# A change to a kernel

A Trainium2 kernel in Tile for eight cores. Each change is traced through the code before it is run; then its result is given, and at the end why.

## The reference

~~~python
import math
import jax, jax.numpy as jnp
from jax import lax
import numpy as np
D_MODEL = 1024
BATCH = 1
SEQ = 2048
DEPTH = 1
EXPAND = 2
D_MIX = EXPAND * D_MODEL
D_CONV = D_MIX // 2
D_LRU = D_MIX - D_CONV
N_CONV_HEADS = 8
N_LRU_HEADS = 16
LRU_HEAD_DIM = D_LRU // N_LRU_HEADS
SHORT_CONV_WIDTH = 3
LRU_CONV_WIDTH = 4
RG_LRU_C = 8.0
RMS_EPS = 1e-6
IN_COLS = 4 * D_CONV + 2 * D_LRU
kernel_name = "hymba_shortconv_rglru_hybrid"
def rms_norm(x, g):
    xf = x.astype(jnp.float32)
    xf = xf * lax.rsqrt(jnp.mean(xf * xf, axis=-1, keepdims=True) + RMS_EPS)
    return xf.astype(x.dtype) * g
def headwise_rms_norm(y, n_heads, g):
    b, s, d = y.shape
    yh = y.reshape(b, s, n_heads, d // n_heads).astype(jnp.float32)
    yh = yh * lax.rsqrt(jnp.mean(yh * yh, axis=-1, keepdims=True) + RMS_EPS)
    return yh.reshape(b, s, d).astype(y.dtype) * g
def causal_depthwise_conv(u, w):
    k_width = w.shape[0]
    s = u.shape[1]
    up = jnp.pad(u, ((0, 0), (k_width - 1, 0), (0, 0)))
    out = up[:, 0:s, :] * w[0]
    for k in range(1, k_width):
        out = out + up[:, k:k + s, :] * w[k]
    return out
def short_conv_mixer(b_gate, c_gate, x_in, conv_w):
    return b_gate * causal_depthwise_conv(c_gate * x_in, conv_w)
def _lru_combine(left, right):
    a1, b1 = left
    a2, b2 = right
    return a1 * a2, a2 * b1 + b2
def rg_lru_mixer(x_in, conv_w, conv_b, w_a, b_a, w_i, b_i, lam):
    bsz, s, d = x_in.shape
    u = causal_depthwise_conv(x_in, conv_w) + conv_b
    uh = u.reshape(bsz, s, N_LRU_HEADS, LRU_HEAD_DIM)
    r = jax.nn.sigmoid(jnp.einsum('bshd,hde->bshe', uh, w_a).reshape(bsz, s, d) + b_a)
    i = jax.nn.sigmoid(jnp.einsum('bshd,hde->bshe', uh, w_i).reshape(bsz, s, d) + b_i)
    log_a = RG_LRU_C * r.astype(jnp.float32) * jax.nn.log_sigmoid(lam.astype(jnp.float32))
    a = jnp.exp(log_a)
    mult = jnp.sqrt(-jnp.expm1(2.0 * log_a))
    drive = mult * (i * u).astype(jnp.float32)
    _, h = lax.associative_scan(_lru_combine, (a, drive), axis=1)
    return h.astype(x_in.dtype)
def setup_float32(seed: int = 0) -> dict:
    key = jax.random.key(0)
    ks = jax.random.split(key, 16)
    f32 = jnp.float32
    x = jax.random.normal(ks[0], (BATCH, SEQ, D_MODEL), f32)
    ln_g = 1.0 + 0.02 * jax.random.normal(ks[1], (D_MODEL,), f32)
    w_in = jax.random.normal(ks[2], (D_MODEL, IN_COLS), f32) * D_MODEL ** -0.5
    conv_w = jax.random.normal(ks[3], (SHORT_CONV_WIDTH, D_CONV), f32) * SHORT_CONV_WIDTH ** -0.5
    lru_conv_w = jax.random.normal(ks[4], (LRU_CONV_WIDTH, D_LRU), f32) * LRU_CONV_WIDTH ** -0.5
    lru_conv_b = 0.02 * jax.random.normal(ks[5], (D_LRU,), f32)
    w_a = jax.random.normal(ks[6], (N_LRU_HEADS, LRU_HEAD_DIM, LRU_HEAD_DIM), f32) * LRU_HEAD_DIM ** -0.5
    b_a = 0.02 * jax.random.normal(ks[7], (D_LRU,), f32)
    w_i = jax.random.normal(ks[8], (N_LRU_HEADS, LRU_HEAD_DIM, LRU_HEAD_DIM), f32) * LRU_HEAD_DIM ** -0.5
    b_i = 0.02 * jax.random.normal(ks[9], (D_LRU,), f32)
    a_init = jax.random.uniform(ks[10], (D_LRU,), f32, minval=0.9, maxval=0.999)
    lam = jnp.log(a_init) - jnp.log1p(-a_init)
    conv_out_g = 1.0 + 0.02 * jax.random.normal(ks[11], (D_CONV,), f32)
    lru_out_g = 1.0 + 0.02 * jax.random.normal(ks[12], (D_LRU,), f32)
    w_out = jax.random.normal(ks[13], (D_MIX, D_MODEL), f32) * D_MIX ** -0.5
    final_g = 1.0 + 0.02 * jax.random.normal(ks[14], (D_MODEL,), f32)
    return {"x": x, "ln_g": ln_g, "w_in": w_in, "conv_w": conv_w,
            "lru_conv_w": lru_conv_w, "lru_conv_b": lru_conv_b,
            "w_a": w_a, "b_a": b_a, "w_i": w_i, "b_i": b_i, "lam": lam,
            "conv_out_g": conv_out_g, "lru_out_g": lru_out_g,
            "w_out": w_out, "final_g": final_g}
def reference_float32(x, ln_g, w_in, conv_w, lru_conv_w, lru_conv_b, w_a, b_a, w_i, b_i,
              lam, conv_out_g, lru_out_g, w_out, final_g):
    h = x
    for _ in range(DEPTH):
        xn = rms_norm(h, ln_g)
        proj = jnp.einsum('bsd,de->bse', xn, w_in)
        splits = [D_CONV, 2 * D_CONV, 3 * D_CONV, 4 * D_CONV, 4 * D_CONV + D_LRU]
        b_gate, c_gate, x_conv, g_conv, x_lru, g_lru = jnp.split(proj, splits, axis=-1)
        y_conv = short_conv_mixer(b_gate, c_gate, x_conv, conv_w)
        y_conv = headwise_rms_norm(y_conv, N_CONV_HEADS, conv_out_g) * jax.nn.silu(g_conv)
        y_lru = rg_lru_mixer(x_lru, lru_conv_w, lru_conv_b, w_a, b_a, w_i, b_i, lam)
        y_lru = headwise_rms_norm(y_lru, N_LRU_HEADS, lru_out_g) * jax.nn.silu(g_lru)
        y = jnp.concatenate([y_conv, y_lru], axis=-1)
        h = h + jnp.einsum('bse,ed->bsd', y, w_out)
    return rms_norm(h, final_g)
_drawn_inputs = setup_float32
def setup_float32(seed=0):
    import zlib
    import numpy as np
    out = dict(_drawn_inputs(seed))
    spreads = {}
    factors = {'ln_g': 2.87,
     'b_a': 8.0,
     'b_i': 8.0,
     'conv_out_g': 32.34,
     'lru_out_g': 32.691,
     'final_g': 8.26,
     'lru_conv_b': 3.058}
    for name, (base, spread) in spreads.items():
        noise = np.random.default_rng([zlib.crc32(name.encode()), seed]).standard_normal(out[name].shape)
        drawn = base * np.exp(spread * noise) if base else spread * noise
        out[name] = __import__('jax').numpy.asarray(drawn.astype(out[name].dtype))
    for name, factor in factors.items():
        out[name] = (out[name] * factor).astype(out[name].dtype)
    return out
def setup_inputs():
    return {k: jnp.asarray(v).astype(jnp.bfloat16) for k, v in setup_float32(0).items()}
def reference(**inputs):
    out = reference_float32(**{k: v.astype(jnp.float32) for k, v in inputs.items()})
    return jax.tree.map(lambda v: v.astype(jnp.bfloat16), out)
~~~

## The kernel

This version passes the check below.

~~~python
from contextlib import ExitStack
import ml_dtypes
import numpy as np
import concourse.bass as bass
from concourse import mybir
from concourse.libnrt import PhysicalAddress, get_dma_mask_from_physical, logical_to_physical_core_id
ACT = mybir.ActivationFunctionType
ALU = mybir.AluOpType
AX = mybir.AxisListType
BF = mybir.dt.bfloat16
F32 = mybir.dt.float32
NLE = "natural_log_exp_and_others"
SILU = "silu_and_others"
ALL8 = [list(range(8))]
def input_shard_spec():
    return {"x": (None, ("core_a", "core_b", "hbm"), None)}
def constants():
    ca = np.zeros((128, 384), np.float32)
    ca[:, :128] = np.eye(128)
    ca[:, 128:256] = 1.0 / 128
    for h in range(2):
        ca[h * 64:h * 64 + 64, 256 + h * 64:320 + h * 64] = 1.0 / 64
    ct = np.zeros((8, 32), np.float32)
    for r in range(8):
        for i in range(8):
            ct[r, i] = 1.0 if (0 < i < r) else 0.0
            ct[r, 8 + i] = 0.0 if (i < r or i == 0) else 1.0
            ct[r, 16 + i] = 1.0 if i < r else 0.0
            ct[r, 24 + i] = 1.0 if i == r - 1 else 0.0
    return ca.astype(ml_dtypes.bfloat16), ct
def kernel(tc, ins, outs):
    nc = tc.nc
    pe, dve, act, pl, sp = nc.tensor, nc.vector, nc.scalar, nc.gpsimd, nc.sync
    ca, ct = constants()
    ca_d = nc.inline_tensor(ca, name="const_a")
    ct_d = nc.inline_tensor(ct, name="const_t")
    x2 = ins["x"].rearrange("b s d -> (b s) d")
    out2 = outs[0].rearrange("b s d -> (b s) d")
    w_in, w_out = ins["w_in"], ins["w_out"]
    with ExitStack() as st:
        st.enter_context(tc.manual_schedule(engines={mybir.EngineType.PE, mybir.EngineType.Activation, mybir.EngineType.Pool,
                                                    mybir.EngineType.SP}))
        P = st.enter_context(tc.sbuf_pool(name="P", bufs=1))
        R = st.enter_context(tc.sbuf_pool(name="R", bufs=2))
        PS = st.enter_context(tc.psum_pool(name="PS", bufs=6))
        PG = st.enter_context(tc.psum_pool(name="PG", bufs=2))
        def T(name, shape, dt=BF, tag=None):
            return P.tile(shape, dt, name=name, tag=tag or name)
        def psum(name, dt=F32, n=512):
            return PS.tile([128, n], dt, name=name, tag="ps")
        def psg(name):
            return PG.tile([128, 512], F32, name=name, tag="pg")
        xt = [T(f"x{i}", [128, 1024]) for i in range(2)]
        cat = T("cat", [128, 384])
        lgr = T("lgr", [8, 128])
        rows = T("rows", [104, 128])
        sp.dma_start(out=xt[0][:], in_=x2[0:128, :])
        act.dma_start(out=xt[1][:], in_=x2[128:256, :])
        sp.dma_start(out=cat[:], in_=ca_d[:, :])
        act.dma_start(out=lgr[:], in_=ins["ln_g"].rearrange("(j p) -> j p", p=128))
        off = {}
        r0 = 0
        for nm, n in (("lam", 8), ("lru_conv_w", 32), ("lru_conv_b", 8), ("b_a", 8), ("b_i", 8), ("conv_w", 24),
                      ("conv_out_g", 8), ("lru_out_g", 8)):
            src = ins[nm]
            src = src.rearrange("k (j p) -> (k j) p", p=128) if len(src.shape) == 2 else src.rearrange("(j p) -> j p", p=128)
            pl.dma_start(out=rows[r0:r0 + n, :], in_=src)
            off[nm] = r0
            r0 += n
        wgc = T("wgc", [128, 4, 8, 256], tag="big0")
        wxl = T("wxl", [128, 4, 8, 256], tag="big1")
        wgl = T("wgl", [128, 4, 8, 256])
        wc1 = T("wc1", [128, 2, 8, 512])
        wcv = [[T(f"wc{q}{i}", [128, 8, 512]) for i in range(2)] if q != 1 else [wc1[:, 0], wc1[:, 1]] for q in range(3)]
        loads = []
        def after(ins, other):
            tc.add_manual_dep(ins.ins, other.ins.name,
                              mybir.DependencyInfo(mybir.DependencyClass.Sync, mybir.DependencyReason.DATA))
        def big_load(out, in_):
            ins = sp.dma_start(out=out, in_=in_)
            if len(loads) >= 3:
                after(ins, loads[-3])
            loads.append(ins)
        def wload(t, col, n):
            big_load(t, w_in[:, col:col + n].rearrange("(k p) c -> p k c", p=128))
        for p in range(4):
            wload(wgc[:, p], 3072 + 256 * p, 256)
        pid = sp.partition_id()
        tab = T("tab", [128, 32], F32)
        wload(wxl[:, 0], 4096, 256)
        sp.dma_start(out=tab[:], in_=ct_d[bass.ds(pid, 1), :].squeeze(0).partition_broadcast(128))
        wag = T("wag", [128, 8, 128])
        wig = T("wig", [128, 8, 128])
        zz = T("zz", [128, 512], tag="m1")
        dve.memset(zz[:], 0.0)
        dve.memset(wag[:].bitcast(mybir.dt.uint32), 0)
        dve.memset(wig[:].bitcast(mybir.dt.uint32), 0)
        for s in range(2):
            for w, t in (("w_a", wag), ("w_i", wig)):
                sp.dma_start(out=t[s * 64:(s + 1) * 64, :, s * 64:(s + 1) * 64],
                             in_=ins[w].rearrange("(j s) d e -> s d j e", s=2)[s])
        for p in range(1, 4):
            wload(wxl[:, p], 4096 + 256 * p, 256)
        fg = T("fg", [128, 1024])
        for i in range(2):
            for q, col in ((1, 1024), (2, 2048), (0, 0)):
                for c in range(2):
                    wload(wcv[q][i][:, :, 256 * c:256 * c + 256], col + 512 * i + 256 * c, 256)
        for p in range(4):
            wload(wgl[:, p], 5120 + 256 * p, 256)
        woa = T("woa", [128, 2, 4, 1024], tag="big0")
        wo = [woa[:, 0], woa[:, 1]] + [T(f"wo{i}", [128, 4, 1024])[:] for i in (2, 3)]
        def wo_load(i):
            for c in range(2):
                r = i * 512 + c * 256
                big_load(wo[i][:, 2 * c:2 * c + 2, :], w_out[r:r + 256, :].rearrange("(k p) d -> p k d", p=128))
        wo_load(0)
        wo_load(1)
        ident = cat[:, 0:128]
        act.preload_act_table_set(NLE)
        epst = T("epst", [128, 2], F32)
        dve.memset(epst[:, 0:1], 1e-6)
        dve.memset(epst[:, 1:2], 1e-18)
        warm = psg("warm")
        xT = T("xT", [128, 8, 260])
        ss = T("ss", [128, 8], F32)
        scr = T("scr", [128, 1024])
        xn = [T(f"xnn{i}", [128, 1024], tag=f"xn{i}") for i in range(2)]
        lng = T("lng", [128, 8], F32)
        def ln_stats(i):
            act.activation(scr[:, 0:512], xt[i][:, 0:512], ACT.Square, scale=1.0 / 32, accum_out=ss[:, 4 * i:4 * i + 1])
            dve.scalar_tensor_tensor(scr[:, 512:1024], xt[i][:, 512:1024], 1.0 / 1024, xt[i][:, 512:1024],
                                     ALU.mult, ALU.mult, accum_out=ss[:, 4 * i + 1:4 * i + 2])
            dve.tensor_scalar(ss[:, 4 * i + 1:4 * i + 2], ss[:, 4 * i + 1:4 * i + 2], 1e-6, None, ALU.add)
            act.activation(ss[:, 4 * i + 2:4 * i + 3], ss[:, 4 * i:4 * i + 1], ACT.Ln, bias=ss[:, 4 * i + 1:4 * i + 2])
            act.activation(ss[:, 4 * i + 3:4 * i + 4], ss[:, 4 * i + 2:4 * i + 3], ACT.Exp, scale=-0.5)
        tps = {}
        def ln_transpose(i):
            dve.tensor_scalar(xn[i][:], xt[i][:], ss[:, 4 * i + 3:4 * i + 4], None, ALU.mult)
            tp = tps[i] = PS.tile([128, 8, 128], BF, name="tp", tag="ps")
            for k in range(8):
                pe.transpose(tp[:, k, :], xn[i][:, k * 128:(k + 1) * 128], ident)
        def ln_evac(i):
            lo = 4 + i * 128
            tp = tps[i]
            for k0, k1 in ((0, 3), (3, 5)):
                dve.tensor_tensor(xT[:, k0:k1, lo:lo + 128], tp[:, k0:k1],
                                  lng[:, k0:k1].unsqueeze(2).to_broadcast([128, k1 - k0, 128]), ALU.mult)
            for k in (5, 6, 7):
                act.activation(xT[:, k, lo:lo + 128], tp[:, k, :], ACT.Copy, scale=lng[:, k:k + 1])
        def warm_up(n):
            for _ in range(n):
                pe.matmul(warm[:], lhsT=zz[:, 0:128], rhs=zz[:], start=True, stop=True)
        warm_up(9)
        ln_stats(0)
        pl0 = psg("pl0")
        pl0b = pl0[:].bitcast(BF)
        pe.transpose(pl0b[:, 0:8], lgr[:], ident[0:8, 0:8])
        dve.tensor_copy(lng[:], pl0b[:, 0:8])
        ln_stats(1)
        ln_transpose(0)
        warm_up(4)
        ln_transpose(1)
        warm_up(2)
        ln_evac(0)
        ln_evac(1)
        hx = T("hx", [128, 8, 4])
        dve.tensor_copy(hx[:], xT[:, :, 256:260])
        evh = T("evh", [128, 8, 32])
        with tc.collective(replica_groups=ALL8, shared_outs=[evh[:]], sems=1) as cc:
            inc = cc.remote_dma_broadcast_einops(evh[:], hx[:].rearrange("p k f -> p (k f)"), remote_sem=cc.sems[0],
                                                 repeat="R p f -> S p R f")
            cc.wait_inc(cc.sems[0], inc, acquire=[evh[:]])
        sgc = T("sgc", [128, 8, 256])
        gps = {}
        def g_mm(w, p, lo, n):
            for t in range(2):
                for k in range(8):
                    pe.matmul(gps[p][:, t * 256 + lo:t * 256 + lo + n], lhsT=w[:, p, k, t * 128:(t + 1) * 128],
                              rhs=xT[:, k, 4 + lo:4 + lo + n], start=(k == 0), stop=(k == 7))
        def g_silu(p, sg):
            act.activation(sg[:, 2 * p:2 * p + 2, :], gps[p][:].rearrange("p (t s) -> p t s", t=2), ACT.Silu)
        for p in range(2):
            gps[p] = psum("gps")
            g_mm(wgc, p, 0, 128)
        for p in range(2):
            g_mm(wgc, p, 128, 128)
        pp = psg("pp")
        ppb = pp[:].bitcast(BF)
        pe.transpose(ppb[:, 0:104], rows[:], ident[0:104, 0:104])
        prm = T("prm", [128, 104], F32)
        dve.tensor_copy(prm[:], ppb[:, 0:104])
        def pcol(nm, idx):
            return prm[:, off[nm] + idx:off[nm] + idx + 1]
        lam = prm[:, off["lam"]:off["lam"] + 8]
        ls = T("ls", [128, 8, 8], F32)
        L = lambda i: ls[:, i, :]
        s4 = T("s4", [128, 8], F32)
        hba = T("hba", [128, 16], F32)
        dve.tensor_scalar(L(7), lam, -1.0, None, ALU.mult)
        dve.tensor_tensor(L(0), lam, L(7), ALU.max)
        act.activation(L(1), L(0), ACT.Exp, scale=-1.0)
        dve.tensor_scalar(L(2), L(1), 1.0, None, ALU.add)
        act.activation(L(3), L(2), ACT.Ln)
        act.preload_act_table_set(SILU)
        dve.tensor_scalar(L(4), L(2), -1.0, None, ALU.add)
        dve.tensor_tensor(L(4), L(1), L(4), ALU.subtract)
        dve.reciprocal(L(5), L(2))
        dve.tensor_tensor(L(4), L(4), L(5), ALU.mult)
        dve.tensor_scalar(L(7), L(7), 0.0, None, ALU.max)
        dve.tensor_tensor(L(4), L(4), L(7), ALU.add)
        dve.tensor_tensor(L(3), L(3), L(4), ALU.add)
        dve.tensor_scalar(s4[:], L(3), -4.0, None, ALU.mult)
        dve.tensor_scalar(hba[:], prm[:, off["b_a"]:off["b_a"] + 16], 0.5, None, ALU.mult)
        for p in range(2):
            g_silu(p, sgc)
        for p in range(2, 4):
            gps[p] = psum("gps")
            g_mm(wgc, p, 0, 256)
            g_silu(p, sgc)
        for j in range(8):
            pl.tensor_scalar(sgc[:, j, :], sgc[:, j, :], pcol("conv_out_g", j), 0.0, ALU.mult, ALU.add)
        htmp = T("htmp", [128, 32, 8])
        dve.tensor_tensor(htmp[:], evh[:].rearrange("p r f -> p f r"),
                          tab[:, 24:32].unsqueeze(1).to_broadcast([128, 32, 8]), ALU.mult)
        with nc.allow_low_precision("one nonzero term"):
            dve.tensor_reduce(xT[:, :, 0:4], htmp[:].rearrange("p (k f) r -> p k f r", f=4), AX.X, ALU.add)
        la = T("la", [128, 8, 256], F32)
        t2 = T("t2", [128, 8, 256], F32)
        iu = T("iu", [128, 8, 256])
        rsum = T("rsum", [128, 8], F32)
        pxs, ubs = {}, {}
        def pe_x(j):
            pxs[j] = psum("px")
            for k in range(8):
                pe.matmul(pxs[j][:, 0:260], lhsT=wxl[:, j // 2, k, (j % 2) * 128:(j % 2 + 1) * 128], rhs=xT[:, k, :],
                          start=(k == 0), stop=(k == 7))
        def u_taps(j):
            px = pxs[j]
            u32 = R.tile([128, 256], F32, name="u32", bufs=3)
            act.activation(u32[:], px[:, 1:257], ACT.Identity, scale=pcol("lru_conv_w", j), bias=pcol("lru_conv_b", j))
            for k in (1, 2):
                dve.scalar_tensor_tensor(u32[:], px[:, 1 + k:257 + k], pcol("lru_conv_w", k * 8 + j), u32[:], ALU.mult, ALU.add)
            ubs[j] = R.tile([128, 256], BF, name="ub", bufs=3)
            dve.scalar_tensor_tensor(ubs[j][:], px[:, 4:260], pcol("lru_conv_w", 24 + j), u32[:], ALU.mult, ALU.add)
        def gates(j):
            pg = psg("pg")
            pe.matmul(pg[:, 0:256], lhsT=wag[:, j, :], rhs=ubs[j][:], start=True, stop=True)
            pe.matmul(pg[:, 256:512], lhsT=wig[:, j, :], rhs=ubs[j][:], start=True, stop=True)
            rt = R.tile([128, 256], F32, name="rt")
            act.activation(rt[:], pg[:, 0:256], ACT.Tanh, scale=0.5, bias=hba[:, j:j + 1], accum_out=rsum[:, j:j + 1])
            it = R.tile([128, 256], BF, name="it")
            act.activation(it[:], pg[:, 256:512], ACT.Tanh, scale=0.5, bias=hba[:, 8 + j:9 + j])
            pl.tensor_scalar(la[:, j, :], rt[:], s4[:, j:j + 1], s4[:, j:j + 1], ALU.mult, ALU.add)
            if j % 2 == 0:
                i1 = R.tile([128, 256], F32, name="i1", bufs=1)
                pl.tensor_scalar(i1[:], it[:], 1.0, 1.0, ALU.mult, ALU.add)
                pl.tensor_tensor(iu[:, j, :], i1[:], ubs[j][:], ALU.mult)
            else:
                dve.scalar_tensor_tensor(iu[:, j, :], it[:], 1.0, ubs[j][:], ALU.add, ALU.mult)
        cs = T("cs", [128, 8, 260])
        y_t = T("y_t", [128, 8, 256])
        sqc = T("sqc", [128, 8, 256], tag="sq")
        cvs, cxs, cxp = {}, {}, {}
        def proj(q, h, out, lo, n):
            for k in range(8):
                pe.matmul(out, lhsT=wcv[q][h // 4][:, k, (h % 4) * 128:(h % 4 + 1) * 128], rhs=xT[:, k, lo:lo + n],
                          start=(k == 0), stop=(k == 7))
        def conv_c(h):
            pc = psum("pc")
            proj(1, h, pc[:, 0:260], 0, 260)
            act.copy(cs[:, h, :], pc[:, 0:260])
        def conv_x(h):
            px = psum("pxc")
            proj(2, h, px[:, 0:260], 0, 260)
            cxs[h] = R.tile([128, 260], BF, name="cx", bufs=4)
            cxp[h] = px
        def conv_cx(h):
            px = cxp[h]
            dve.tensor_tensor(cxs[h][:], cs[:, h, :], px[:, 0:260], ALU.mult)
        def taps(h, on_pool):
            if h % 2 == 0:
                cvs[h // 2] = R.tile([128, 2, 256], F32, name="cv", bufs=2)
            cv = cvs[h // 2][:, h % 2, :]
            cx = cxs[h]
            w = [pcol("conv_w", 8 * k + h) for k in range(3)]
            if on_pool:
                tmp = R.tile([128, 256], F32, name="ctmp", bufs=1)
                pl.tensor_scalar(cv, cx[:, 2:258], w[0], 0.0, ALU.mult, ALU.add)
                for k in (1, 2):
                    pl.tensor_scalar(tmp[:], cx[:, 2 + k:258 + k], w[k], 0.0, ALU.mult, ALU.add)
                    pl.tensor_tensor(cv, cv, tmp[:], ALU.add)
            else:
                dve.tensor_scalar(cv, cx[:, 2:258], w[0], None, ALU.mult)
                for k in (1, 2):
                    dve.scalar_tensor_tensor(cv, cx[:, 2 + k:258 + k], w[k], cv, ALU.mult, ALU.add)
        def conv_b(i):
            pb = psum("pb")
            for t in range(2):
                proj(0, 2 * i + t, pb[:, t * 256:(t + 1) * 256], 4, 256)
            return pb
        def conv_y(i, pb):
            s = slice(2 * i, 2 * i + 2)
            dve.tensor_tensor(y_t[:, s, :], cvs[i][:], pb[:].rearrange("p (t s) -> p t s", t=2), ALU.mult)
            act.activation(sqc[:, s, :], y_t[:, s, :], ACT.Square)
        pe_x(0)
        pe_x(1)
        u_taps(0)
        for j in range(8):
            if j < 6:
                pe_x(j + 2)
            else:
                conv_x(j - 6)
            if j < 7:
                u_taps(j + 1)
            if j % 2 == 1 and j < 7:
                conv_c(j // 2)
            if j == 7:
                conv_c(3)
                conv_x(2)
            gates(j)
            if j == 4:
                act.activation(t2[:, 0:4, :], la[:, 0:4, :], ACT.Tanh, scale=-1.0)
        act.activation(t2[:, 4:8, :], la[:, 4:8, :], ACT.Tanh, scale=-1.0)
        carry = T("carry", [128, 16], F32)
        at = T("at", [128, 8], F32)
        m1 = {}
        mu = {}
        G = [slice(0, 4), slice(4, 8)]
        act.preload_act_table_set(NLE)
        def decay_a(g):
            act.activation(la[:, G[g], :], la[:, G[g], :], ACT.Exp)
        def decay_l(g):
            m1[g] = T("m1", [128, 4, 256], F32, tag=("m1", "sq")[g])
            act.activation(m1[g][:], t2[:, G[g], :], ACT.Ln, scale=0.5, bias=epst[:, 1:2])
            act.activation(t2[:, G[g], :], t2[:, G[g], :], ACT.Ln, bias=1.0)
            dve.tensor_tensor(m1[g][:], m1[g][:], t2[:, G[g], :], ALU.subtract)
        def decay_m(g):
            mu[g] = T("mu", [128, 4, 256], tag=("scr", "mu1")[g])
            act.activation(mu[g][:], m1[g][:], ACT.Exp, scale=0.5)
            dve.tensor_tensor(iu[:, G[g], :], mu[g][:], iu[:, G[g], :], ALU.mult)
        def scan1(j):
            dve.tensor_tensor_scan(t2[:, j, :], la[:, j, :], iu[:, j, :], 0.0, ALU.mult, ALU.add)
        def X(*hs):
            for h in hs:
                conv_x(h)
        def C(*hs):
            for h in hs:
                conv_c(h)
        def norm(i, sq, mat, z):
            sl = slice(2 * i, 2 * i + 2)
            ps = psg("pn")
            pe.matmul(ps[:], lhsT=mat, rhs=sq[:, sl, :].rearrange("p t s -> p (t s)"), start=True, stop=True)
            l1 = R.tile([128, 512], F32, name="l1")
            act.activation(l1[:], ps[:], ACT.Ln, bias=epst[:, 0:1])
            r1 = R.tile([128, 512], BF, name="r1")
            act.activation(r1[:], l1[:], ACT.Exp, scale=-0.5)
            dve.tensor_tensor(z[:, sl, :], z[:, sl, :], r1[:].rearrange("p (t s) -> p t s", t=2), ALU.mult)
        def conv_norm(i):
            norm(i, sqc, cat[:, 128:256], sgc)
        def gate_y(eng, i):
            sl = slice(2 * i, 2 * i + 2)
            eng.tensor_tensor(sgc[:, sl, :], sgc[:, sl, :], y_t[:, sl, :], ALU.mult)
        decay_l(0)
        decay_a(0)
        decay_m(0)
        C(4, 5)
        decay_l(1)
        decay_a(1)
        decay_m(1)
        for j in range(4):
            scan1(j)
        dve.scalar_tensor_tensor(at[:], rsum[:], 256.0, s4[:], ALU.add, ALU.mult)
        act.activation(carry[:, 0:8], at[:], ACT.Exp)
        for j in range(4, 8):
            scan1(j)
        carry_done = dve.tensor_copy(carry[:, 8:16], t2[:, :, 255:256].rearrange("p j o -> p (j o)"))
        conv_cx(0)
        taps(0, True)
        conv_cx(1)
        taps(1, True)
        conv_cx(2)
        X(3)
        conv_cx(3)
        taps(2, True)
        taps(3, True)
        pb0 = conv_b(0)
        conv_y(0, pb0)
        gate_y(pl, 0)
        X(4, 5)
        conv_cx(4)
        conv_cx(5)
        every = T("every", [128, 8, 16], F32)
        with tc.collective(replica_groups=ALL8, shared_outs=[every[:]], sems=1) as cc:
            taps(4, True)
            inc = cc.remote_dma_broadcast_einops(every[:], carry[:], remote_sem=cc.sems[0], repeat="R p f -> S p R f")
            cc.wait_inc(cc.sems[0], inc, acquire=[every[:]])
        del loads[:]
        loads += [carry_done] * 3
        wo_load(2)
        wo_load(3)
        sp.dma_start(out=fg[:], in_=ins["final_g"][:].partition_broadcast(128))
        C(6, 7)
        taps(5, False)
        pb1 = conv_b(1)
        conv_norm(0)
        conv_y(1, pb1)
        gate_y(pl, 1)
        cA = T("cA", [128, 8, 8], F32)
        cH = T("cH", [128, 8, 8], F32)
        cS = T("cS", [128, 8, 8], F32)
        ev = every[:].rearrange("p r (w j) -> p w j r", w=2)
        def tb(c):
            return tab[:, c:c + 8].unsqueeze(1).to_broadcast([128, 8, 8])
        def fl(t):
            return t[:].rearrange("p j r -> p (j r)")
        dve.tensor_tensor(cA[:], ev[:, 0], tb(0), ALU.mult)
        dve.tensor_tensor(cA[:], cA[:], tb(8), ALU.add)
        dve.tensor_tensor(cH[:], ev[:, 1], tb(16), ALU.mult)
        dve.tensor_tensor_scan(fl(cS), fl(cA), fl(cH), 0.0, ALU.mult, ALU.add)
        hb = T("hb", [128, 8, 256], tag="cs")
        def scan2(j):
            dve.tensor_tensor_scan(hb[:, j, :], la[:, j, :], iu[:, j, :], cS[:, j, 7:8], ALU.mult, ALU.add)
        X(6, 7)
        conv_cx(6)
        conv_cx(7)
        pb2 = conv_b(2)
        conv_norm(1)
        conv_y(2, pb2)
        gate_y(pl, 2)
        taps(6, False)
        taps(7, False)
        pb3 = conv_b(3)
        conv_y(3, pb3)
        gate_y(dve, 3)
        for k in range(8):
            w = wo[2 + k // 4][:, k % 4, :]
            pl.tensor_scalar(w, w, pcol("lru_out_g", k), 0.0, ALU.mult, ALU.add)
        conv_norm(2)
        for j in range(8):
            scan2(j)
        sgl = T("sgl", [128, 8, 256])
        zc, zl = sgc, sgl
        sql = T("sql", [128, 8, 256], tag="m1")
        for p in range(2):
            gps[p] = psum("gps")
            g_mm(wgl, p, 0, 256)
        conv_norm(3)
        act.preload_act_table_set(SILU)
        for p in range(2, 4):
            gps[p] = psum("gps")
            g_mm(wgl, p, 0, 256)
        def gate_h(i):
            sl = slice(2 * i, 2 * i + 2)
            act.activation(sql[:, sl, :], hb[:, sl, :], ACT.Square)
            dve.tensor_tensor(sgl[:, sl, :], sgl[:, sl, :], hb[:, sl, :], ALU.mult)
        g_silu(0, sgl)
        g_silu(1, sgl)
        gate_h(0)
        g_silu(2, sgl)
        gate_h(1)
        g_silu(3, sgl)
        gate_h(2)
        gate_h(3)
        act.preload_act_table_set(NLE)
        scr = T("scr2", [128, 1024], tag="scr")
        ot = [T(f"ot{i}", [128, 1024], tag=f"xn{i}") for i in range(2)]
        fs = T("fs", [128, 8], F32)
        po = {}
        def po_first(i, d):
            po[i, d] = psum("po")
            if i == 1:
                pe.matmul(po[i, d][:], lhsT=ident, rhs=xt[i][:, d * 512:(d + 1) * 512], start=True, stop=False)
        def po_mm(i, d, z, half, ks):
            for k in ks:
                pe.matmul(po[i, d][:], lhsT=z[:, k, i * 128:(i + 1) * 128],
                          rhs=wo[half * 2 + k // 4][:, k % 4, d * 512:(d + 1) * 512],
                          start=(i == 0 and half == 0 and k == 0), stop=(half == 1 and k == 7))
        hres = T("hres", [128, 2, 512], F32, tag="sq")
        def fin_sq(i, d):
            sl = slice(d * 512, (d + 1) * 512)
            h = po[i, d][:]
            if i == 0:
                dve.tensor_tensor(hres[:, d, :], po[i, d][:], xt[i][:, sl], ALU.add)
                h = hres[:, d, :]
            act.activation(scr[:, sl], h, ACT.Square, scale=1.0 / 32, accum_out=fs[:, 4 * i + d:4 * i + d + 1])
            return h
        def fin_out(i, hs):
            b = 4 * i
            act.activation(fs[:, b + 2:b + 3], fs[:, b + 1:b + 2], ACT.Ln, bias=fs[:, b:b + 1])
            act.activation(fs[:, b + 3:b + 4], fs[:, b + 2:b + 3], ACT.Exp, scale=-0.5)
            act.activation(scr[:, 0:512], hs[0], ACT.Copy, scale=fs[:, b + 3:b + 4])
            dve.scalar_tensor_tensor(ot[i][:, 512:1024], hs[1], fs[:, b + 3:b + 4], fg[:, 512:1024], ALU.mult, ALU.mult)
            dve.tensor_tensor(ot[i][:, 0:512], scr[:, 0:512], fg[:, 0:512], ALU.mult)
        def half0(i, d):
            po_first(i, d)
            po_mm(i, d, zc, 0, range(8))
        def last(i):
            hs = []
            for d in range(2):
                po_mm(i, d, zl, 1, range(8))
                hs.append(fin_sq(i, d))
                if d == 0:
                    dve.tensor_scalar(fs[:, 4 * i:4 * i + 1], fs[:, 4 * i:4 * i + 1], 1e-6, None, ALU.add)
            fin_out(i, hs)
        def lru_norm(i):
            norm(i, sql, cat[:, 256:384], sgl)
        half0(0, 0)
        lru_norm(0)
        lru_norm(1)
        half0(0, 1)
        lru_norm(2)
        lru_norm(3)
        half0(1, 0)
        last(0)
        half0(1, 1)
        last(1)
        fin = [T(f"fin{i}", [128, 8, 1024], tag=("big1", "wc1")[i]) for i in range(2)]
        groups = [(0, (1, 4)), (0, (2, 5)), (0, (6, 3, 7))] + [(1, (r,)) for r in (1, 4, 2, 5, 6, 3, 7)]
        def sem_of(i, r):
            return [n for n, (gi, rs) in enumerate(groups) if gi == i and r in rs][0]
        with tc.collective(replica_groups=ALL8, shared_outs=[fin[0][:], fin[1][:]], sems=len(groups)) as cc:
            for arm in tc.SwitchCoreId([mybir.EngineType.Pool], n=128):
                rank = arm.logical % 8
                root = logical_to_physical_core_id(arm.logical - rank, arm.node_id_4, trn_type="TRN2")
                mask = get_dma_mask_from_physical(arm.pa.phys, root)
                dst = PhysicalAddress.from_phys(root, node_id=arm.node_id_4)
                for i in range(2):
                    if rank != 0:
                        cc.remote_dma(fin[i][:, rank, :], ot[i][:], remote_sem=cc.sems[sem_of(i, rank)], pid=dst.pnc,
                                      routing_id=dst.rid, dma_engine_mask=mask)
                if rank == 0:
                    cc.wait_entry_barrier(synchronizes=[fin[0][:], fin[1][:]])
                    for i, rs in groups:
                        cc.wait_inc(cc.sems[sem_of(i, rs[0])], sum(16 if r < 4 else 8 for r in rs),
                                    acquire=[fin[i][:, r, :] for r in rs])
        o4 = out2.rearrange("(r i p) d -> i p r d", r=8, i=2)
        with tc.If(pid == 0):
            for n, (i, rs) in enumerate(groups):
                if n in (0, 3):
                    sp.dma_start(out=o4[i][:, 0], in_=ot[i][:])
                for r in rs:
                    sp.dma_start(out=o4[i][:, r], in_=fin[i][:, r, :])
~~~

## The check

Each version is built for the chip and then run in the instruction-level simulator with its race detector on. The run must end, and the outputs must be finite and agree with the reference within bounds. A version can fail by a data race, a semaphore race, a deadlock, NaN or inf, wrong values, a read of memory that it has not written, or a refusal by the build. The simulator fills memory that was never written with NaN and refuses most reads of bytes that still belong to an earlier tile. Tile gives a tile its slot at its first write; tiles of one tag take their slots in the order in which the code first writes them, while other ready work may be reordered; a deadlock over slots is found when the kernel is built.

## Change 1, to the kernel above

~~~diff
--- before.py
+++ after.py
@@ -38,8 +38,9 @@
     out2 = outs[0].rearrange("b s d -> (b s) d")
     w_in, w_out = ins["w_in"], ins["w_out"]
     with ExitStack() as st:
-        st.enter_context(tc.manual_schedule(engines={mybir.EngineType.PE, mybir.EngineType.Activation, mybir.EngineType.Pool,
-                                                    mybir.EngineType.SP}))
+        E = mybir.EngineType
+        region = ExitStack()
+        region.enter_context(tc.manual_schedule(engines={E.PE, E.Activation, E.Pool, E.SP}))
         P = st.enter_context(tc.sbuf_pool(name="P", bufs=1))
         R = st.enter_context(tc.sbuf_pool(name="R", bufs=2))
         PS = st.enter_context(tc.psum_pool(name="PS", bufs=6))
@@ -266,10 +267,13 @@
             for k in range(8):
                 pe.matmul(out, lhsT=wcv[q][h // 4][:, k, (h % 4) * 128:(h % 4 + 1) * 128], rhs=xT[:, k, lo:lo + n],
                           start=(k == 0), stop=(k == 7))
+        pcs = {}
+        def pe_c(h):
+            pcs[h] = psum("pc")
+            proj(1, h, pcs[h][:, 0:260], 0, 260)
         def conv_c(h):
-            pc = psum("pc")
-            proj(1, h, pc[:, 0:260], 0, 260)
-            act.copy(cs[:, h, :], pc[:, 0:260])
+            pe_c(h)
+            act.copy(cs[:, h, :], pcs[h][:, 0:260])
         def conv_x(h):
             px = psum("pxc")
             proj(2, h, px[:, 0:260], 0, 260)
@@ -302,6 +306,8 @@
         def conv_y(i, pb):
             s = slice(2 * i, 2 * i + 2)
             dve.tensor_tensor(y_t[:, s, :], cvs[i][:], pb[:].rearrange("p (t s) -> p t s", t=2), ALU.mult)
+        def conv_sq(i):
+            s = slice(2 * i, 2 * i + 2)
             act.activation(sqc[:, s, :], y_t[:, s, :], ACT.Square)
         pe_x(0)
         pe_x(1)
@@ -309,18 +315,21 @@
         for j in range(8):
             if j < 6:
                 pe_x(j + 2)
-            else:
-                conv_x(j - 6)
             if j < 7:
                 u_taps(j + 1)
             if j % 2 == 1 and j < 7:
                 conv_c(j // 2)
+            if j == 6:
+                conv_x(0)
+                conv_c(3)
             if j == 7:
-                conv_c(3)
+                conv_x(1)
                 conv_x(2)
             gates(j)
             if j == 4:
                 act.activation(t2[:, 0:4, :], la[:, 0:4, :], ACT.Tanh, scale=-1.0)
+        region.close()
+        st.enter_context(tc.manual_schedule())
         act.activation(t2[:, 4:8, :], la[:, 4:8, :], ACT.Tanh, scale=-1.0)
         carry = T("carry", [128, 16], F32)
         at = T("at", [128, 8], F32)
@@ -334,10 +343,12 @@
             m1[g] = T("m1", [128, 4, 256], F32, tag=("m1", "sq")[g])
             act.activation(m1[g][:], t2[:, G[g], :], ACT.Ln, scale=0.5, bias=epst[:, 1:2])
             act.activation(t2[:, G[g], :], t2[:, G[g], :], ACT.Ln, bias=1.0)
+        def decay_s(g):
             dve.tensor_tensor(m1[g][:], m1[g][:], t2[:, G[g], :], ALU.subtract)
         def decay_m(g):
             mu[g] = T("mu", [128, 4, 256], tag=("scr", "mu1")[g])
             act.activation(mu[g][:], m1[g][:], ACT.Exp, scale=0.5)
+        def drive(g):
             dve.tensor_tensor(iu[:, G[g], :], mu[g][:], iu[:, G[g], :], ALU.mult)
         def scan1(j):
             dve.tensor_tensor_scan(t2[:, j, :], la[:, j, :], iu[:, j, :], 0.0, ALU.mult, ALU.add)
@@ -351,61 +362,90 @@
             sl = slice(2 * i, 2 * i + 2)
             ps = psg("pn")
             pe.matmul(ps[:], lhsT=mat, rhs=sq[:, sl, :].rearrange("p t s -> p (t s)"), start=True, stop=True)
-            l1 = R.tile([128, 512], F32, name="l1")
+            l1 = R.tile([128, 512], F32, name="l1", bufs=1)
             act.activation(l1[:], ps[:], ACT.Ln, bias=epst[:, 0:1])
-            r1 = R.tile([128, 512], BF, name="r1")
+            r1 = R.tile([128, 512], BF, name="r1", bufs=4)
             act.activation(r1[:], l1[:], ACT.Exp, scale=-0.5)
-            dve.tensor_tensor(z[:, sl, :], z[:, sl, :], r1[:].rearrange("p (t s) -> p t s", t=2), ALU.mult)
+            return lambda: dve.tensor_tensor(z[:, sl, :], z[:, sl, :], r1[:].rearrange("p (t s) -> p t s", t=2), ALU.mult)
         def conv_norm(i):
-            norm(i, sqc, cat[:, 128:256], sgc)
+            return norm(i, sqc, cat[:, 128:256], sgc)
         def gate_y(eng, i):
             sl = slice(2 * i, 2 * i + 2)
             eng.tensor_tensor(sgc[:, sl, :], sgc[:, sl, :], y_t[:, sl, :], ALU.mult)
         decay_l(0)
-        decay_a(0)
-        decay_m(0)
-        C(4, 5)
-        decay_l(1)
-        decay_a(1)
-        decay_m(1)
-        for j in range(4):
-            scan1(j)
-        dve.scalar_tensor_tensor(at[:], rsum[:], 256.0, s4[:], ALU.add, ALU.mult)
-        act.activation(carry[:, 0:8], at[:], ACT.Exp)
-        for j in range(4, 8):
-            scan1(j)
-        carry_done = dve.tensor_copy(carry[:, 8:16], t2[:, :, 255:256].rearrange("p j o -> p (j o)"))
         conv_cx(0)
         taps(0, True)
         conv_cx(1)
         taps(1, True)
+        dve.scalar_tensor_tensor(at[:], rsum[:], 256.0, s4[:], ALU.add, ALU.mult)
         conv_cx(2)
+        taps(2, True)
+        for h in (4, 5):
+            pe_c(h)
+            dve.tensor_copy(cs[:, h, :], pcs[h][:, 0:260])
         X(3)
         conv_cx(3)
-        taps(2, True)
         taps(3, True)
+        decay_s(0)
+        decay_a(0)
+        decay_m(0)
+        decay_l(1)
+        decay_a(1)
         pb0 = conv_b(0)
-        conv_y(0, pb0)
-        gate_y(pl, 0)
         X(4, 5)
         conv_cx(4)
+        taps(4, True)
         conv_cx(5)
+        conv_y(0, pb0)
+        drive(0)
+        gate_y(dve, 0)
+        C(6, 7)
+        scan1(0)
+        scan1(1)
+        scan1(2)
+        decay_s(1)
+        decay_m(1)
+        act.activation(carry[:, 0:8], at[:], ACT.Exp)
+        scan1(3)
+        drive(1)
+        for j in range(4, 8):
+            scan1(j)
+        carry_done = dve.tensor_copy(carry[:, 8:16], t2[:, :, 255:256].rearrange("p j o -> p (j o)"))
         every = T("every", [128, 8, 16], F32)
         with tc.collective(replica_groups=ALL8, shared_outs=[every[:]], sems=1) as cc:
-            taps(4, True)
             inc = cc.remote_dma_broadcast_einops(every[:], carry[:], remote_sem=cc.sems[0], repeat="R p f -> S p R f")
             cc.wait_inc(cc.sems[0], inc, acquire=[every[:]])
+        taps(5, True)
         del loads[:]
         loads += [carry_done] * 3
         wo_load(2)
         wo_load(3)
         sp.dma_start(out=fg[:], in_=ins["final_g"][:].partition_broadcast(128))
-        C(6, 7)
-        taps(5, False)
+        conv_sq(0)
         pb1 = conv_b(1)
-        conv_norm(0)
+        X(6, 7)
+        z0 = conv_norm(0)
         conv_y(1, pb1)
-        gate_y(pl, 1)
+        conv_sq(1)
+        conv_cx(6)
+        conv_cx(7)
+        gate_y(dve, 1)
+        taps(6, False)
+        taps(7, False)
+        pb2 = conv_b(2)
+        pb3 = conv_b(3)
+        z1 = conv_norm(1)
+        conv_y(3, pb3)
+        conv_sq(3)
+        gate_y(dve, 3)
+        conv_y(2, pb2)
+        conv_sq(2)
+        gate_y(dve, 2)
+        for k in range(8):
+            w = wo[2 + k // 4][:, k % 4, :]
+            pl.tensor_scalar(w, w, pcol("lru_out_g", k), 0.0, ALU.mult, ALU.add)
+        z0()
+        z1()
         cA = T("cA", [128, 8, 8], F32)
         cH = T("cH", [128, 8, 8], F32)
         cS = T("cS", [128, 8, 8], F32)
@@ -414,55 +454,49 @@
             return tab[:, c:c + 8].unsqueeze(1).to_broadcast([128, 8, 8])
         def fl(t):
             return t[:].rearrange("p j r -> p (j r)")
-        dve.tensor_tensor(cA[:], ev[:, 0], tb(0), ALU.mult)
-        dve.tensor_tensor(cA[:], cA[:], tb(8), ALU.add)
-        dve.tensor_tensor(cH[:], ev[:, 1], tb(16), ALU.mult)
-        dve.tensor_tensor_scan(fl(cS), fl(cA), fl(cH), 0.0, ALU.mult, ALU.add)
+        def combine():
+            dve.tensor_tensor(cA[:], ev[:, 0], tb(0), ALU.mult)
+            dve.tensor_tensor(cA[:], cA[:], tb(8), ALU.add)
+            dve.tensor_tensor(cH[:], ev[:, 1], tb(16), ALU.mult)
+            dve.tensor_tensor_scan(fl(cS), fl(cA), fl(cH), 0.0, ALU.mult, ALU.add)
         hb = T("hb", [128, 8, 256], tag="cs")
         def scan2(j):
             dve.tensor_tensor_scan(hb[:, j, :], la[:, j, :], iu[:, j, :], cS[:, j, 7:8], ALU.mult, ALU.add)
-        X(6, 7)
-        conv_cx(6)
-        conv_cx(7)
-        pb2 = conv_b(2)
-        conv_norm(1)
-        conv_y(2, pb2)
-        gate_y(pl, 2)
-        taps(6, False)
-        taps(7, False)
-        pb3 = conv_b(3)
-        conv_y(3, pb3)
-        gate_y(dve, 3)
-        for k in range(8):
-            w = wo[2 + k // 4][:, k % 4, :]
-            pl.tensor_scalar(w, w, pcol("lru_out_g", k), 0.0, ALU.mult, ALU.add)
-        conv_norm(2)
-        for j in range(8):
-            scan2(j)
+        combine()
         sgl = T("sgl", [128, 8, 256])
         zc, zl = sgc, sgl
         sql = T("sql", [128, 8, 256], tag="m1")
-        for p in range(2):
+        gps[0] = psum("gps")
+        g_mm(wgl, 0, 0, 256)
+        z3 = conv_norm(3)
+        z2 = conv_norm(2)
+        act.preload_act_table_set(SILU)
+        for p in range(1, 4):
             gps[p] = psum("gps")
             g_mm(wgl, p, 0, 256)
-        conv_norm(3)
-        act.preload_act_table_set(SILU)
-        for p in range(2, 4):
-            gps[p] = psum("gps")
-            g_mm(wgl, p, 0, 256)
+        def sq_h(i):
+            sl = slice(2 * i, 2 * i + 2)
+            act.activation(sql[:, sl, :], hb[:, sl, :], ACT.Square)
         def gate_h(i):
             sl = slice(2 * i, 2 * i + 2)
-            act.activation(sql[:, sl, :], hb[:, sl, :], ACT.Square)
             dve.tensor_tensor(sgl[:, sl, :], sgl[:, sl, :], hb[:, sl, :], ALU.mult)
+        scan2(0)
+        scan2(1)
+        z3()
+        z2()
+        for j in range(2, 8):
+            scan2(j)
         g_silu(0, sgl)
         g_silu(1, sgl)
-        gate_h(0)
+        sq_h(0)
         g_silu(2, sgl)
-        gate_h(1)
+        sq_h(1)
         g_silu(3, sgl)
-        gate_h(2)
-        gate_h(3)
         act.preload_act_table_set(NLE)
+        sq_h(2)
+        sq_h(3)
+        for i in range(4):
+            gate_h(i)
         scr = T("scr2", [128, 1024], tag="scr")
         ot = [T(f"ot{i}", [128, 1024], tag=f"xn{i}") for i in range(2)]
         fs = T("fs", [128, 8], F32)
@@ -504,13 +538,15 @@
                     dve.tensor_scalar(fs[:, 4 * i:4 * i + 1], fs[:, 4 * i:4 * i + 1], 1e-6, None, ALU.add)
             fin_out(i, hs)
         def lru_norm(i):
-            norm(i, sql, cat[:, 256:384], sgl)
+            return norm(i, sql, cat[:, 256:384], sgl)
+        def lru_norm(i):
+            return norm(i, sql, cat[:, 256:384], sgl)
         half0(0, 0)
-        lru_norm(0)
-        lru_norm(1)
+        lru_norm(0)()
+        lru_norm(1)()
         half0(0, 1)
-        lru_norm(2)
-        lru_norm(3)
+        lru_norm(2)()
+        lru_norm(3)()
         half0(1, 0)
         last(0)
         half0(1, 1)
~~~

### Trace

1. The diff, hunk by hunk:
- `manual_schedule` is split. A first region covers PE, Activation, Pool and SP. A second one, `tc.manual_schedule()`, opens after the gate loop.
- `conv_c` is split into `pe_c` plus the copy (PSUM tag "ps", `cs`).
- `conv_y` loses its Square, which becomes `conv_sq` (`sqc`, tag "sq").
- In the gate loop, `conv_x(0..2)` and `conv_c(3)` move within j=6 and j=7.
- `decay_l` and `decay_m` are split into `decay_s` and `drive` (`m1`, `mu`, `iu`, `t2`).
- `norm` gets `l1` bufs=1 and `r1` bufs=4, and returns its final multiply as a lambda.
- The main sequence is reordered: `cv`, `cx`, `ps`, `pg`, `t2`, `carry`, and the collective on `every`.
- The carry combine becomes a function, and `gate_h` is split into `sq_h` and `gate_h`.
- `lru_norm` is defined twice and called as `lru_norm(i)()`.

2. Does the region split break a context? `region` is an ExitStack of its own, closed by `region.close()`, and the pools stay on `st`, which closes after the second region. The default argument presumably means every engine, DVE included; the builder's definition is not printed. If so, DVE follows code order. Every data dependence points backwards in code order, so a cycle could come only from a slot whose old tile is still used later in the code than the new tile's first write. Shared tags are therefore checked for such an inversion.

3. Tag "ps", 6 slots. The loop's tail writes px6 (j=4), px7 and pc2 (j=5), pxc0 and pc3 (j=6), pxc1 and pxc2 (j=7). Pxc2, the seventh, needs one free slot; px6's last reads are in `u_taps(6)` at j=5, earlier in the code. In the new region `conv_cx(0)`, `conv_cx(1)` and `conv_cx(2)` read those three before `pe_c(4)`. Then come pc4, pc5, pxc3, pb0, pxc4, pxc5, pc6, pc7. Pb0, pxc4 and pxc5 are read by `conv_y(0, pb0)`, `conv_cx(4)` and `conv_cx(5)` before `C(6, 7)`. Next are pb1, pxc6, pxc7, pb2, pb3. Pb2 comes after `conv_y(1, pb1)` and both `conv_cx` calls, and `conv_y(3)` and `conv_y(2)` precede `gps[0]`. The four `gps` tiles are read by `g_silu` before `po`. No tile six positions later needs an older one still awaiting a reader further down.

4. Tag "cv", bufs=2. `cvs[0]` is written by taps 0 and 1, `cvs[1]` by taps 2 and 3. `cvs[2]` is first written by `taps(4, True)`, but the code now puts `conv_y(0, pb0)`, the last reader of `cvs[0]`, after it. Is that a deadlock? Pool stops at the first `pl.tensor_scalar` of taps(4) until conv_y(0) ends. DVE reaches conv_y(0) after `conv_cx(4)` and `conv_cx(5)`. Those need pxc4 and pxc5 (PE), cs4 and cs5 (earlier DVE copies) and slots of `cx`. Tag `cx` has 4: cx4 needs cx0 free, cx5 needs cx1 free, and taps(0) and taps(1) sit earlier on Pool. Conv_y(0) itself needs pb0, issued before `X(4, 5)`, and `cvs[0]`. Nothing on that chain waits for taps(4), so it is a wait and not a cycle. An inversion between two manually ordered queues also exists in the passing code: `wo_load(0)` writes `woa` (tag "big0") on SP before the code reaches the PE reads of `wgc` in the same slot. So a blocked queue head lets other engines go on.

5. The rest of `cv` and `cx`. `cvs[3]` is opened by `taps(6, False)` on DVE. Its predecessor `cvs[1]` is last read by conv_y(1), earlier on DVE. Were it later, DVE would hang on itself; it is not. Cx6 and cx7 need taps(2) and taps(3), both on Pool ahead of taps(4). `ctmp` has one buffer and is used only on Pool in order.

6. Tag "sq": m1[1], then `sqc`, then `hres`. `decay_l(1)` writes m1[1]; its last read is `decay_m(1)`. The first `sqc` write is `conv_sq(0)`, after that in code and on Activation. This is what the split of the Square protects: with the Square still inside conv_y(0), `sqc` would have been written between decay_l(1) and decay_m(1). `hres` comes after `conv_norm(2)`, the last `sqc` reader.

7. Other shared tags. "m1": zz, m1[0] (last read `decay_m(0)`), then `sql`, written in `sq_h(0)`. "scr": mu[0], last read in `drive(0)`, then scr2. "cs": `hb` is first written by `scan2(0)`, after `conv_cx(7)`. All point forwards.

8. `r1` and `l1`. `conv_norm(0)` and `(1)` hold two r1 slots until `z0()` and `z1()`; norms 3 and 2 use the other two until `z3()` and `z2()`. Four buffers hold all four even before any reuse, and the later lru norms apply their lambda at once. `l1` with one buffer is written and read only by Activation in order. Space: l1 gives up 2048 bytes per partition, r1 gains 2 × 1024. The net is 0.

9. Values of the scan. Group 0: `decay_l(0)`, `decay_s(0)`, `decay_a(0)`, `decay_m(0)`, `drive(0)`, then scan1(0..2) and later scan1(3). Scan1 overwrites t2[:, 0:4], already read by decay_s(0). Group 1 touches t2[:, 4:8], and decay_s(1) precedes scan1(4). `drive(1)` precedes scan1(4..7). `at` uses `rsum` and `s4`, both complete by the loop's end. `carry` columns 0:8 come from Activation, 8:16 from `carry_done`, both before the broadcast. `scan2` reads unchanged `la` and `iu`, with `cS` from `combine()` after the wait on `every`.

10. The sgc path. Its product now takes conv_out_g, y and r1 in a different place, but the factors commute up to bf16 rounding. conv_sq(0..3) each run before their norm: conv_norm(3) and (2) follow both squares. `z0()`, `z1()`, `z3()`, `z2()` all precede `half0(0, 0)`. Each lambda closes over its own `sl`, `r1`, `z`.

11. Collective and waits. Removing taps(4) from inside the block leaves the broadcast and `wait_inc(..., inc, acquire=[every[:]])` unchanged. Taps(5) now follows on Pool, and conv_y(2), its reader, is after it. A slow peer delays Pool but depends on no later work here. The `carry_done` dependence for `wo_load(2)` precedes the SP loads.

12. Legality. The DVE copies of `pcs[h]` read PSUM and write bf16 SBUF, and Pool still reads only SBUF. The Trainium skill's ScalarE page says filler functions appear in every table set. Square already runs under NLE in ln_stats, so `sq_h(2)` and `(3)` after the NLE preload are served; norms 3 and 2 use Ln and Exp before the SILU preload. The duplicate `lru_norm` is identical.

13. Weighing. No data, slot or semaphore fault was found. The riskiest access is the first write of `cvs[2]` in taps(4) ahead of conv_y(0). It is closed by `conv_y(0, pb0)` needing only taps(0), taps(1), pb0 and DVE work independent of taps(4). What remains is the unseen behaviour of `manual_schedule()` without arguments. The forecast is a pass.

Verdict before the run: it passes the check (chance of passing: 86 in 100).

### Result

The version passed the check.

## Why change 1 passed

A near version gave wrong values:

~~~text
AssertionError: relative error 5.092342e-02 > 2e-2
assert 0.0509234173163631 < 0.02
~~~

From that version to this one:

~~~diff
--- before.py
+++ after.py
@@ -374,8 +374,4 @@
             eng.tensor_tensor(sgc[:, sl, :], sgc[:, sl, :], y_t[:, sl, :], ALU.mult)
         decay_l(0)
-        decay_a(0)
-        decay_m(0)
-        decay_l(1)
-        decay_a(1)
         conv_cx(0)
         taps(0, True)
@@ -392,4 +388,8 @@
         taps(3, True)
         decay_s(0)
+        decay_a(0)
+        decay_m(0)
+        decay_l(1)
+        decay_a(1)
         pb0 = conv_b(0)
         X(4, 5)
@@ -401,10 +401,10 @@
         gate_y(dve, 0)
         C(6, 7)
-        decay_m(1)
-        act.activation(carry[:, 0:8], at[:], ACT.Exp)
         scan1(0)
         scan1(1)
         scan1(2)
         decay_s(1)
+        decay_m(1)
+        act.activation(carry[:, 0:8], at[:], ACT.Exp)
         scan1(3)
         drive(1)
~~~

The place most likely to break is the split of the decay chain. `decay_l` leaves `ln(0.5*t2)` (plus the tiny epst term) in `m1` and `ln(1+t2)` in `t2`. The subtraction, now alone in `decay_s`, turns `m1` into the log that `decay_m` halves and exponentiates. In the passing version `decay_s(0)` stands before `decay_m(0)` and `decay_s(1)` before `decay_m(1)`, so `mu` is sqrt(t2/(2(1+t2))), with t2 the tanh value.

The near version put `decay_m(0)` ahead of `decay_s(0)` and `decay_m(1)` ahead of `decay_s(1)`. Tile derives dependencies from the order of the code, so each Exp read the unsubtracted `m1`, and the later subtraction merely waited for that read. The code then gives sqrt(t2/2), too large by sqrt(1+t2), in both groups' `drive`. Everything is finite, written and ordered, so no race or NaN arises. That agrees with the message: relative error 0.0509 against 0.02. The message names no line, and the share of each group was not run separately. Besides `decay_a` and `decay_l(1)`, only the carry Exp moved, and its input `at` is written earlier in both versions.

The rule comes from the code's arithmetic and Tile's dependency tracking by code order.

On a chip. No chip run of this version is shown, and a pass in the simulator leaves that open.

The trace in hindsight. Step 9 comes nearest: it lists `decay_l(0)`, `decay_s(0)`, `decay_a(0)`, `decay_m(0)` in the right order. It uses `decay_s` only to guard `t2` against the scan and never says that `decay_m` must read the subtracted `m1`; for group 1 that pair is not stated. Step 13 instead ranks `cvs[2]` as riskiest.

Step 11's "A slow peer delays Pool" does not come from `wait_inc`, which by default executes nothing and holds no engine. Later uses of `every` wait, first DVE's reads in `combine()`.

Step 2 guesses with "presumably means every engine"; the result shows the second region builds and runs, not what the default is. It also settles the slot doubt of step 4 for the build.

Step 10 is wrong if its "in a different place" means the order of the factors: in both versions each slice of `sgc` takes conv_out_g, then y in `gate_y`, then r1, so nothing has to commute.

To carry over. When a helper that writes a buffer in place is split into producer, correction and consumer, check at every call site that the correction precedes the consumer in code order, since Tile faithfully orders a read of the uncorrected value.
